# A change to a kernel

A Trainium2 kernel in Tile. Each change is traced through the code before it is run; then its result is given, and at the end why.

## The inputs

From the reference program:

~~~python
D_MODEL = 2048
BATCH = 1
SEQ = 128
DEPTH = 2
DEC_BATCH = 1
DEC_SEQ = 128
PAST_LEN = 128
GRID_W = 64
HEAD_DIM = 64
SHORT_W = 3
ATT_WIDTH = 3 * D_MODEL // 8
N_ATT_HEADS = ATT_WIDTH // HEAD_DIM
N_KV_HEADS = N_ATT_HEADS // 3
ATT_GROUP = N_ATT_HEADS // N_KV_HEADS
ATT_KV = N_KV_HEADS * HEAD_DIM
WINDOW = 128
BLOCK = 128
ROPE_THETA = 10000.0
NEG_INF = -1e30
HY_CH = D_MODEL // 4
HY_ORDER = 2
HY_N_FILT = HY_ORDER - 1
HY_BANDS = 16
HY_EMB = 1 + 2 * HY_BANDS
HY_FFN = 64
HY_MOD_SHIFT = 0.05
HY_DECAY_MIN = -math.log(1e-2) / 1.5
HY_DECAY_MAX = -math.log(1e-2) / 0.3
RWKV_WIDTH = D_MODEL - ATT_WIDTH - HY_CH
N_RWKV_HEADS = RWKV_WIDTH // HEAD_DIM
DECAY_LORA = 96
AAA_LORA = 96
GATE_LORA = 256
RWKV_GN_EPS = 64e-5
MIX_WIDTH = ATT_WIDTH + HY_CH + RWKV_WIDTH
D_FF = 4 * D_MODEL
N_MOD = 6
RMS_EPS = 1e-6
IN_WIDTHS = (ATT_WIDTH, ATT_KV, ATT_KV, (HY_ORDER + 1) * HY_CH, 3 * RWKV_WIDTH,
             2 * DECAY_LORA, 2 * AAA_LORA, GATE_LORA)
~~~

The reference program's inputs, by name, type and shape:

~~~text
x_prompt: float32 [1, 128, 2048]
x_sample: float32 [1, 128, 2048]
cache_k: float32 [1, 2, 128, 4, 64]
cache_v: float32 [1, 2, 128, 4, 64]
state_rwkv: float32 [1, 2, 2, 12, 64, 64]
c: float32 [1, 2048]
c_ctx: float32 [2048]
ada_w: float32 [2, 2048, 12288]
ada_b: float32 [2, 12288]
norm_w: float32 [2, 4, 2048]
w_in: float32 [2, 2048, 5760]
w_out: float32 [2, 2048, 2048]
attn_sink: float32 [2, 12]
hy_short_w: float32 [2, 3, 1536]
hy_f1: float32 [2, 33, 64]
hy_b1: float32 [2, 64]
hy_f2: float32 [2, 64, 64]
hy_b2: float32 [2, 64]
hy_f3: float32 [2, 64, 1024]
hy_decay: float32 [2, 1024]
hy_skip: float32 [2, 1, 512]
rw_short_w: float32 [2, 3, 2304]
rw_w0: float32 [2, 2, 768]
rw_w_up: float32 [2, 2, 96, 768]
rw_a0: float32 [2, 2, 768]
rw_a_up: float32 [2, 2, 96, 768]
rw_g_up: float32 [2, 256, 768]
rw_k_k: float32 [2, 768]
rw_k_a: float32 [2, 768]
rw_r_k: float32 [2, 12, 64]
rw_gn_w: float32 [2, 768]
rw_gn_b: float32 [2, 768]
mlp_w1: float32 [2, 2048, 8192]
mlp_w2: float32 [2, 8192, 2048]
~~~

## The kernel

This version passes the check below. Parts that the changes do not touch are left out, as marked.

~~~python
# ... lines 1 to 6 stand in the diff
F32 = mybir.dt.float32
F32R = mybir.dt.float32r
BF16 = mybir.dt.bfloat16
U8 = mybir.dt.uint8
AF = mybir.ActivationFunctionType
ALU = mybir.AluOpType
AX = mybir.AxisListType
D = 2048
KT = 16
# ... lines 16 to 23 left out
TWO_PI = 2.0 * math.pi
MAGIC = 1.5 * 2.0 ** 23
C_Q, C_K, C_V, C_HY, C_R, C_WA, C_G = 0, 768, 1024, 1280, 2816, 5120, 5504
def _shape_constants():
    c = {}
    c["ident"] = np.eye(128)
# ... lines 30 to 35 left out
    for b in range(3):
        for h in range(2):
            o6[64 * h:64 * h + 64, 6 * b + 2 * b + h] = 1
            s6[2 * b + h, 128 * b + 64 * h:128 * b + 64 * h + 64] = 1
# ... lines 40 to 48 stand in the diff
    c["ropec"] = np.concatenate([np.cos(ar)] * 2 + [np.cos(ac)] * 2, 1)
    c["ropes"] = np.concatenate([-np.sin(ar), np.sin(ar), -np.sin(ac), np.sin(ac)], 1)
    th = 2 * math.pi * ((t[:, None] * t[None, :]) % 256) / 256.0
    alt = (-1.0) ** t
# ... lines 53 to 88 left out
CLASSES = ((128, "t0"), (512, "t1"), (1024, "k1"), (2112, "k2"), (4096, "k4"))
class Pools:
    def __init__(self, pool, caps=None):
        self.pool, self.n, self.caps = pool, 0, caps
    def __call__(self, shape, dt=F32, tag=None, bufs=None):
        self.n += 1
        name = f"{tag or self.pool.name}_{self.n}"
        if self.caps and not bufs:
            size = int(np.prod(shape[1:])) * {U8: 1, BF16: 2}.get(dt, 4)
            tag = next(c for n, c in CLASSES if size <= n)
            bufs = self.caps[tag]
# ... lines 100 to 122 stand in the diff
        self.dr = Pools(es.enter_context(tc.tile_pool(name="dr", bufs=1, space=bass.MemoryType.DRAM)))
        self.side = Side()
        self.adaq = deque()
# ... lines 126 to 129 left out
    def late(self, ins, back=8):
        if len(self.anchors) > back:
            self.tc.add_manual_dep(ins.ins, self.anchors[-1 - back],
                                   mybir.DependencyInfo(mybir.DependencyClass.Sync, mybir.DependencyReason.DATA), reason="late")
        return ins
    def wide(self, tag):
        t = [[self.sb([128, 1024], F32, tag=tag) for h in range(2)] for g in range(2)]
        return [[t[g][c // 2][:, (c % 2) * 512:(c % 2 + 1) * 512] for c in range(4)] for g in range(2)]
    def load(self, out, in_, back=8):
        return self.late(self.nc.gpsimd.dma_start(out, in_), back)
    def zero(self, ap, back=8):
        return self.late(self.nc.gpsimd.memset(ap, 0.0), back)
    def sm(self):
        return self.ps([128, 512], F32, tag="sm", bufs=self.o["sm_bufs"])
    def mm(self):
        return self.ps([128, 1024], F32, tag="mm", bufs=self.o["mm_bufs"])
    def cst(self, name):
        o, n = COFF[name]
        return self.const[:, o:o + n]
    def split(self, src, shape, tag, bufs=None):
        nc = self.nc
        hi = self.sb(shape, F32R, tag=tag + "h", bufs=bufs)
        lo = self.sb(shape, F32R, tag=tag + "l", bufs=bufs)
# ... lines 153 to 155 left out
    def wload(self, src, nk, ncol):
        nc = self.nc
        t = [self.sb([128, 1024], dt, tag=tag, bufs=self.o[key]) for dt, tag, key in
             ((F32, "wr", "raw"), (F32R, "wh", "hi"), (F32R, "wl", "lo"))]
        raw, hi, lo = (x[:, 0:nk * ncol] for x in t)
        v = lambda x: x.rearrange("p (k c) -> p k c", k=nk)
        nc.sync.dma_start(v(raw), src.rearrange("(k p) c -> p k c", p=128))
        nc.scalar.copy(hi, raw)
        nc.vector.tensor_sub(lo, raw, hi)
        return v(hi), v(lo)
    def setup(self):
        nc, sb, A = self.nc, self.sb, self.A
        self.const = sb([128, CONST.shape[1]], F32, tag="const", bufs=1)
        nc.scalar.dma_start(self.const[:], A["const"])
        self.masks = sb([128, MASKS.shape[1]], U8, tag="masks", bufs=1)
# ... lines 171 to 173 left out
        self.ident = self.cst("ident")
# ... lines 175 to 177 left out
        self.x = self.wide("x")
# ... lines 179 to 182 left out
        th = sb([32, 128], F32, tag="cth")
        nc.scalar.activation(th[:], crow[:], AF.Tanh, scale=0.5)
        nc.vector.scalar_tensor_tensor(th[:], th[:], 1.0, crow[:], op0=ALU.add, op1=ALU.mult)
# ... lines 186 to 195 stand in the diff
    def params(self, l):
        nc, sb, A = self.nc, self.sb, self.A
        P = type("P", (), {})()
        groups = [
            [("rwsw", A["rw_short_w"][l].rearrange("w (b p) -> (w b) p", p=128), 54),
             ("hysw", A["hy_short_w"][l].rearrange("w (b p) -> (w b) p", p=128), 36),
             ("w0", A["rw_w0"][l].rearrange("d (b p) -> (d b) p", p=128), 12),
             ("a0", A["rw_a0"][l].rearrange("d (b p) -> (d b) p", p=128), 12),
             ("kk", A["rw_k_k"][l].rearrange("(b p) -> b p", p=128), 6),
             ("ka", A["rw_k_a"][l].rearrange("(b p) -> b p", p=128), 6)],
            [("rk", A["rw_r_k"][l].rearrange("h k -> (h k)").rearrange("(b p) -> b p", p=128), 6),
             ("gw", A["rw_gn_w"][l].rearrange("(b p) -> b p", p=128), 6),
             ("gb", A["rw_gn_b"][l].rearrange("(b p) -> b p", p=128), 6),
             ("nw0", A["norm_w"][l, 0].rearrange("(b p) -> b p", p=128), 16),
             ("nw2", A["norm_w"][l, 2].rearrange("(b p) -> b p", p=128), 16)],
            [("ab", A["ada_b"][l].rearrange("(b p) -> b p", p=128), 96)],
        ]
        for i, gr in enumerate(groups):
            n = sum(r for _, _, r in gr)
            rows = sb([n, 128], F32, tag=f"prow{i}")
# ... lines 216 to 221 left out
            pv = sb([128, n], F32, tag=f"pv{i}", bufs=2)
            nc.scalar.copy(pv[:], ps[:, 0:n])
            o = 0
            for nm, ap, r in gr:
                setattr(P, nm, pv[:, o:o + r])
                o += r
        P.hw = sb([128, 24], F32, tag="phw", bufs=2)
        nc.vector.tensor_scalar_mul(P.hw[:, 0:12], P.w0, 0.5)
        nc.vector.tensor_scalar_mul(P.hw[:, 12:24], P.a0, 0.5)
        P.kc = sb([128, 12], F32, tag="pkc", bufs=2)
        nc.vector.tensor_scalar_mul(P.kc[:, 0:6], P.ka, 0.5)
        nc.vector.tensor_scalar(P.kc[:, 6:12], P.ka, -0.5, 1.0, op0=ALU.mult, op1=ALU.add)
        P.sink = sb([128, 2 * NH], F32, tag="psink", bufs=2)
        nc.gpsimd.dma_start(P.sink[:, 0:NH], A["attn_sink"][l].partition_broadcast(128))
        nc.vector.tensor_scalar_mul(P.sink[:, NH:], P.sink[:, 0:NH], -1.0)
        P.mod = {i: sb([128, KT, 2], F32, tag=f"mod{i}", bufs=2) for i in (0, 1, 3, 4)}
        P.gate = {i: self.dr([2, D], F32, tag=f"gate{l}_{i}") for i in (2, 5)}
# ... lines 239 to 281 stand in the diff
        for i in vecs:
            for cg in range(4):
                self.adaq.append(((l, i, cg), self.ada_group(l, P, i, cg)))
    def ada_step(self, n):
        while n > 0 and self.adaq:
            try:
                next(self.adaq[0][1])
# ... lines 289 to 294 stand in the diff
    def rstd(self, parts, n):
        nc, sb = self.nc, self.sb
        s = sb([128, 1], F32, tag="rs1")
# ... lines 298 to 303 left out
    def sumsq(self, src, dst):
        j = self.sb([128, 512], BF16, tag="junk")
        self.nc.scalar.activation(j[:], src, AF.Square, accum_out=dst)
# ... lines 307 to 309 left out
    def norm(self, P, parts, isc, ish):
        nc, sb = self.nc, self.sb
        act = [(sb([128, 4, 256], F32R, tag="acth"), sb([128, 4, 256], F32R, tag="actl")) for c in range(4)]
        rst = [self.rstd(parts[g][:], D) for g in range(2)]
        for c in range(4):
            for g in range(2):
# ... lines 316 to 318 left out
                pv = ps[:].rearrange("p (a b) -> p a b", a=4)
# ... lines 320 to 329 left out
                hi = act[c][0][:, :, g * 128:(g + 1) * 128]
# ... lines 331 to 333 left out
    def ws(self, act, w, widths, ps):
        nc = self.nc
        ncol = sum(widths)
        nk = 2 if ncol > 256 else 4
        for kq in range(KT // nk):
            hi, lo = self.wload(w[kq * nk * 128:(kq + 1) * nk * 128, :], nk, ncol)
            for kk in range(nk):
                k = kq * nk + kk
                hh, hl = act[k // 4][0][:, k % 4, :], act[k // 4][1][:, k % 4, :]
                c0 = 0
                for b, wd in enumerate(widths):
                    o = ps[0:wd, b * 256:(b + 1) * 256]
                    h, lw = hi[:, kk, c0:c0 + wd], lo[:, kk, c0:c0 + wd]
                    m = nc.tensor.matmul(o, lhsT=h, rhs=hh, start=(k == 0 and b % 2 == 0), stop=False, skip_group_check=True)
                    if b == 0 and kk == 0:
                        self.anchors.append(m.ins.name)
                    nc.tensor.matmul(o, lhsT=h, rhs=hl, start=False, stop=False, skip_group_check=True)
# ... lines 351 to 372 stand in the diff
        v = ps.rearrange("p (g t) -> p g t", g=2)
        u = self.sb([128, 2, 128], F32, tag=tag, bufs=bufs)
        nc.scalar.activation(u[:], v, AF.Copy, scale=wv[:, nb + b:nb + b + 1])
        nc.vector.scalar_tensor_tensor(u[:, :, 1:], v[:, :, :-1], wv[:, b:b + 1], u[:, :, 1:], op0=ALU.mult, op1=ALU.add)
        nc.vector.scalar_tensor_tensor(u[:, :, :-1], v[:, :, 1:], wv[:, 2 * nb + b:2 * nb + b + 1], u[:, :, :-1], op0=ALU.mult, op1=ALU.add)
        return u
    def sin_(self, ps, bias, tag):
        nc, sb = self.nc, self.sb
# ... lines 381 to 383 left out
        nc.vector.tensor_scalar(n[:], x[:], 1.0 / TWO_PI, MAGIC, op0=ALU.mult, op1=ALU.add)
        nc.vector.tensor_scalar_sub(n[:], n[:], MAGIC)
        p1 = float(np.float32(6.28125))
        p2 = float(np.float32(TWO_PI - p1))
        nc.vector.scalar_tensor_tensor(x[:], n[:], -p1, x[:], op0=ALU.mult, op1=ALU.add)
# ... lines 389 to 394 left out
    def hyena_filter(self, l):
        nc, sb, A = self.nc, self.sb, self.A
# ... lines 397 to 410 left out
        ps = self.sm()
# ... lines 412 to 414 left out
        ps = self.sm()
# ... lines 416 to 428 left out
        hs = sb([128, 512], F32, tag="hhs")
# ... lines 430 to 434 left out
        for i, (m, src) in enumerate((("cosm", hs), ("sinm", hd), ("cosn", hs))):
# ... lines 436 to 441 left out
    def hyena(self, l, P, g0, z):
        nc, sb = self.nc, self.sb
        pz = [self.sm(), self.sm()]
        H = []
        for i in range(3):
            h = sb([128, 512], F32, tag=f"hH{i}")
            self.load(h[:], self.H[l][i])
            H.append(h)
        for j in range(4):
            for g in range(2):
                nc.tensor.transpose(pz[g][:, j * 128:(j + 1) * 128], z[j][:, g, :], self.ident)
            yield
        Y = []
        for g in range(2):
            zt = sb([128, 512], F32, tag="hzt")
            nc.scalar.copy(zt[:], pz[g][:])
            pa, pb = self.sm(), self.sm()
            nc.tensor.matmul(pa[:], lhsT=self.cst("cosm"), rhs=zt[:], start=True, stop=True)
            nc.tensor.matmul(pb[:], lhsT=self.cst("fb"), rhs=zt[:], start=True, stop=True)
            ya = sb([128, 512], F32, tag="hya")
            yb = sb([128, 512], F32, tag="hyb")
            t = sb([128, 512], F32, tag="hyt")
            t2 = sb([128, 512], F32, tag="hyt")
            nc.vector.tensor_mul(ya[:], pa[:], H[0][:])
            nc.vector.tensor_mul(t[:], pb[:], H[1][:])
            yield
            nc.vector.tensor_mul(t2[:], pa[:], H[1][:])
            nc.vector.tensor_mul(yb[:], pb[:], H[2][:])
            yield
            nc.vector.tensor_sub(ya[:], ya[:], t[:])
            nc.vector.tensor_add(yb[:], yb[:], t2[:])
            Y.append((ya, yb))
            yield
        for j in range(4):
            ps = self.sm()
            for g in range(2):
                o = ps[:, g * 128:(g + 1) * 128]
                nc.tensor.matmul(o, lhsT=Y[g][0][:, j * 128:(j + 1) * 128], rhs=self.cst("ia"), start=True, stop=False)
                nc.tensor.matmul(o, lhsT=Y[g][1][:, j * 128:(j + 1) * 128], rhs=self.cst("ib"), start=False, stop=True)
            f = sb([128, 256], F32, tag=f"o{6 + j}")
            nc.vector.tensor_mul(f[:], ps[:, 0:256], g0[j][:].rearrange("p g t -> p (g t)"))
            self.oT[6 + j] = f[:]
            if "oT" in self.dbg:
                self.dbg["oT"](6 + j, f)
            yield
    def attention(self, l, P, qk, v):
        nc, sb, A, O = self.nc, self.sb, self.A, self.O
# ... lines 489 to 512 left out
        for g in range(2):
            src = qk[0] if g == 0 else rq
# ... lines 515 to 518 left out
            nk = 128 * (g + 1)
# ... lines 520 to 534 left out
            for par in range(2):
                o = 64 * par
                for b0, hpb in (((0, 4), (4, 2)), ((0, 2), (2, 2), (4, 2)))[g]:
# ... lines 538 to 557 left out
                    for j in range(hpb):
                        for i in range(g + 1):
                            nc.tensor.transpose(ps[:, j * nk + i * 128:j * nk + (i + 1) * 128], pe[:, j, i * 128:(i + 1) * 128], self.ident)
                    pT = sb([128, hpb, nk], F32, tag="apT")
                    nc.scalar.copy(pT[:].rearrange("p j n -> p (j n)"), ps[:, 0:hpb * nk])
                    po = self.sm()
                    for j, h in enumerate(heads):
# ... lines 565 to 568 left out
                    for j in range(0, hpb, 2):
                        nc.scalar.copy(oa[(b0 + j) // 2][o:o + 64, :, g * 128:(g + 1) * 128],
                                       po[o:o + 64, j * 128:(j + 2) * 128].rearrange("p (b t) -> p b t", b=2))
                    yield
        for b in range(6):
            self.oT[b] = oa[b // 2][:, b % 2, :]
    def rwkv_init(self):
# ... lines 576 to 581 stand in the diff
        P.tw = sb([96, 512], F32, tag="rtw")
        P.ad = sb([96, 512], F32, tag="rad")
        nc.scalar.activation(P.tw[:], ps_wa[0:96, 0:512], AF.Tanh)
        nc.scalar.copy(P.ad[:], ps_wa[0:96, 512:1024])
    def rwkv_gate(self, ps_g, P):
        nc, sb = self.nc, self.sb
        P.sg = sb([128, 512], F32, tag="rsg")
        nc.scalar.activation(P.sg[:], ps_g[:, 0:512], AF.Tanh, scale=0.5)
        nc.vector.tensor_scalar(P.sg[:], P.sg[:], 0.5, 0.5, op0=ALU.mult, op1=ALU.add)
    def rwkv_state(self, l, P, bt):
        nc, sb, A = self.nc, self.sb, self.A
        P.S0 = sb([128, 2, 3, 64], F32, tag="rS0")
        for d in range(2):
            s = sb([64, 6, 64], F32, tag="rs0")
            self.load(s[:], A["state_rwkv"][0, l, d, 6 * bt:6 * bt + 6].rearrange("h v k -> v h k"))
            ps = self.sm()
# ... lines 598 to 600 left out
    def rwkv_kk(self, P, bt, k):
        nc, sb = self.nc, self.sb
        ps = self.sm()
        for bi in range(3):
            b = 3 * bt + bi
            sq = sb([128, 256], F32, tag="rsq")
# ... lines 607 to 612 left out
        P.inv = sb([6, 256], F32, tag="rinv2")
        nc.vector.reciprocal(P.inv[:], inv[:])
        yield
    def rwkv_stage1(self, l, P, bt, bi, r, k, v):
        nc, sb, A, R = self.nc, self.sb, self.A, self.R
        b = 3 * bt + bi
        fl = lambda t: t[:].rearrange("p g t -> p (g t)")
        cs = slice(b * 128, (b + 1) * 128)
# ... lines 621 to 624 left out
        ps = self.sm()
        for g in range(2):
            nc.tensor.transpose(ps[:, g * 128:(g + 1) * 128], v[:, g, :], self.ident)
        vT = sb([128, 2, 128], F32, tag="rvT")
        nc.scalar.copy(fl(vT), ps[:, 0:256])
        ps = self.sm()
# ... lines 631 to 637 left out
        ps = self.sm()
# ... lines 639 to 650 left out
        I = sb([128, 4, 129], F32, tag="rI")
# ... lines 652 to 654 left out
        ps = self.sm()
        nc.tensor.matmul(ps[:, 0:256], lhsT=self.cst("sel6")[0:6, 128 * bi:128 * bi + 128], rhs=P.inv[:], start=True, stop=True)
        kk = sb([128, 256], F32, tag="rkk")
# ... lines 658 to 660 left out
        ps = self.sm()
# ... lines 662 to 672 left out
        ZR = sb([128, 2, 2, 2, 128], F32, tag="rZR")
        KB = sb([128, 2, 2, 2, 128], F32, tag="rKB")
        g2 = lambda a: a.rearrange("p (g t) -> p g t", g=2)
# ... lines 676 to 684 left out
        ps = self.sm()
        for d in range(2):
            kf = sb([128, 2, 128], F32, tag="rkf")
            sc = (E[:, 0, 128:129], I[:, 2, 0:1])[d]
            nc.scalar.activation(kf[:], KB[:, d, 0, :, :], AF.Copy, scale=sc)
            for i in range(2):
                nc.tensor.transpose(ps[:, (2 * d + i) * 128:(2 * d + i + 1) * 128], kf[:, i, :], self.ident)
        KBt = sb([128, 2, 2, 128], F32, tag="rKBt")
        nc.scalar.copy(KBt[:].rearrange("p d i c -> p (d i c)"), ps[:])
        S0 = sb([128, 2, 2, 64], F32, tag="rS0s")
        self.zero(S0[:])
        for d in range(2):
            sc = (I[:, 1, 0:1], E[:, 3, 128:129])[d]
            for h in range(2):
                hs = slice(64 * h, 64 * h + 64)
                nc.scalar.activation(S0[hs, d, h, :], P.S0[hs, d, bi, :], AF.Copy, scale=sc[hs])
        yield
# ... lines 702 to 790 stand in the diff
                ps = self.sm()
                for i in range(2):
                    n = 2 * j + i
                    nc.tensor.matmul(ps[:, i * 256:(i + 1) * 256], lhsT=XD[:, d, n, :], rhs=LA[d][:, n, :], start=True, stop=True)
                    if j == 0:
                        nc.tensor.matmul(pB[:, (2 * d + i) * 64:(2 * d + i + 1) * 64], lhsT=XD[:, d, n, :], rhs=KBt[:, d, 1, 64 * i:64 * i + 64], start=True, stop=True)
                nc.scalar.copy(LA[d][:, 2 * j:2 * j + 2, :].rearrange("p i t -> p (i t)"), ps[:])
# ... lines 798 to 803 stand in the diff
            for d in range(2):
                for gh in range(4):
# ... lines 806 to 812 stand in the diff
        for gh in range(4):
            for d in range(2):
                nc.tensor.matmul(ps[:, gh * 64:(gh + 1) * 64], lhsT=LA[d][:, gh, 128:256], rhs=W[:, 4 * d + gh, :], start=(d == 0), stop=(d == 1))
        nc.vector.tensor_add(Y[:].rearrange("p i v -> p (i v)"), Y[:].rearrange("p i v -> p (i v)"), ps[:, 0:256])
        ps = self.sm()
        for d in range(2):
            for h in range(2):
                o = ps[0:64, (2 * d + h) * 64:(2 * d + h + 1) * 64]
                hs = slice(64 * h, 64 * h + 64)
                nc.tensor.matmul(o, lhsT=vT[:, 0, hs], rhs=KBt[:, d, 0, hs], start=True, stop=False)
                nc.tensor.matmul(o, lhsT=W[:, 4 * d + h, :], rhs=Bp[:, 2 * d + h, :], start=False, stop=True)
        sf = sb([64, 2, 2, 64], F32, tag="rsf")
        nc.scalar.copy(sf[:].rearrange("p d h c -> p (d h c)"), ps[0:64, 0:256])
# ... lines 826 to 828 left out
    def rwkv_out(self, l, P, bt):
        nc, sb, A = self.nc, self.sb, self.A
        mean = sb([128, 3, 4], F32, tag="rmn")
        var = sb([128, 3, 4], F32, tag="rvr")
        Yc = []
        for bi in range(3):
            Y = P.st[3 * bt + bi][3]
            nc.vector.reduce_sum(mean[:, bi, :], Y[:], axis=AX.X)
            nc.vector.tensor_scalar_mul(mean[:, bi, :], mean[:, bi, :], 1.0 / 64)
            yc = sb([128, 4, 64], F32, tag="rYc")
            nc.vector.tensor_sub(yc[:], Y[:], mean[:, bi, :].unsqueeze(2).to_broadcast([128, 4, 64]))
            sq = sb([128, 4, 64], F32, tag="rYs")
            nc.scalar.activation(sq[:], yc[:], AF.Square)
            nc.vector.reduce_sum(var[:, bi, :], sq[:], axis=AX.X)
            Yc.append(yc)
            yield
        nc.scalar.activation(var[:], var[:], AF.Sqrt, scale=1.0 / 64, bias=self.eps[:, 1:2])
        nc.vector.reciprocal(var[:], var[:])
        for bi in range(3):
            b = 3 * bt + bi
            yc = Yc[bi]
            nc.vector.tensor_mul(yc[:], yc[:], var[:, bi, :].unsqueeze(2).to_broadcast([128, 4, 64]))
            ps = self.sm()
            for g in range(2):
                nc.tensor.transpose(ps[:, g * 128:(g + 1) * 128], yc[:, 2 * g:2 * g + 2, :].rearrange("p h v -> p (h v)"), self.ident)
            gu = sb([128, 2, 128], F32, tag="rgu")
            self.load(gu[:], A["rw_g_up"][l, :, b * 128:(b + 1) * 128].rearrange("(k p) c -> p k c", p=128))
            pg = self.sm()
            for k in range(2):
                nc.tensor.matmul(pg[:, 0:256], lhsT=gu[:, k, :], rhs=P.sg[:, k * 256:(k + 1) * 256], start=(k == 0), stop=(k == 1))
            t = sb([128, 256], F32, tag=f"o{10 + b}")
            nc.scalar.activation(t[:], ps[:, 0:256], AF.Identity, scale=P.gw[:, b:b + 1], bias=P.gb[:, b:b + 1])
            nc.vector.tensor_add(t[:], t[:], P.st[b][4][:])
            nc.vector.tensor_mul(t[:], t[:], pg[:, 0:256])
            self.oT[10 + b] = t[:]
            if "oT" in self.dbg:
# ... lines 865 to 873 stand in the diff
            yield from self.rwkv_stage1(l, P, bt, bi, u["r", b], u["k", b], u["v", b])
        yield from self.rwkv_invert(P)
        for bi in range(3):
            yield from self.rwkv_stage2(l, P, bt, bi)
# ... lines 878 to 883 stand in the diff
            acc -= n
            self.ada_step(n)
    def mixer(self, l, P, act):
        nc, sb, A = self.nc, self.sb, self.A
        W = A["w_in"][l]
        lhs = [(act[k // 4][0][:, k % 4, :], act[k // 4][1][:, k % 4, :]) for k in range(KT)]
        self.rwkv_init()
        self.oT = {}
        P.st = {}
        u = {}
        o = self.o
        ada = o.get("ada_mix", 1.0)
        ps = self.mm()
        self.run(self.ws(act, W[:, C_WA:C_WA + 384], [96] * 4, ps), 1, ada)
        self.rwkv_lora(ps, P)
        ps = self.mm()
        self.run(self.ws(act, W[:, C_G:C_G + 256], [128] * 2, ps), o.get("sh", 4), ada)
        self.rwkv_gate(ps, P)
        def rkv(bt):
            for i, nm in ((1, "k"), (0, "r"), (2, "v")):
                ps = self.mm()
                c0 = C_R + 768 * i + 384 * bt
                self.run(self.ws(act, W[:, c0:c0 + 384], [128] * 3, ps), o.get("sr", 3), ada)
                for bi in range(3):
# ... lines 908 to 926 stand in the diff
            c0 = C_HY + 512 * i
            self.run(self.ws(act, W[:, c0:c0 + 512], [128] * 4, ps), o.get("sh", 4), ada)
            hy.append([self.conv(ps[:, j * 256:(j + 1) * 256], P.hysw, 12, 4 * i + j, f"hu{i}") for j in range(4)])
# ... lines 930 to 967 stand in the diff
        parts = [sb([128, 4], F32, tag="ssx") for g in range(2)]
        rst = [self.rstd(ss[g][:], D) for g in range(2)]
        if last:
            out = [self.O["y_prompt"][0], self.O["y_sample"][0]]
        else:
            self.nx += 1
            dt = self.dr([2, 128, D], F32, tag=f"xd{self.nx}")
            out = [dt[0], dt[1]]
        for c in range(4):
            for g in range(2):
                s = slice(c * 512, (c + 1) * 512)
                gb = sb([128, 512], F32, tag="gb")
                self.late(nc.sync.dma_start(gb[:], P.gate[i][g, s].partition_broadcast(128)), 2)
                xo = sb([128, 512], F32, tag="xo")
                self.late(nc.sync.dma_start(xo[:], self.xd[g][:, s]), 2)
                a = acc[g][c]
# ... lines 984 to 986 left out
                if not last:
                    self.sumsq(a, parts[g][:, c:c + 1])
        self.x, self.xd = acc, out
        return parts
    def mlp(self, l, P, act):
        nc, sb, A = self.nc, self.sb, self.A
# ... lines 993 to 999 stand in the diff
            self.run(self.ws(act, W1[:, fg * 512:(fg + 1) * 512], [128] * 4, ps), 1, ada)
            fh = sb([128, 4, 256], F32R, tag="fh")
            fl = [sb([128, 256], F32R, tag="fl") for j in range(4)]
            for h in range(2):
# ... lines 1004 to 1007 left out
                hi = fh[:, 2 * h:2 * h + 2, :].rearrange("p a b -> p (a b)")
                nc.scalar.copy(hi, t[:])
                for j in range(2):
                    js = slice(j * 256, (j + 1) * 256)
                    nc.vector.tensor_sub(fl[2 * h + j][:], t[:, js], hi[:, js])
            for j in range(4):
                f[4 * fg + j] = (fh[:, j, :], fl[j][:])
# ... lines 1015 to 1021 stand in the diff
                    if c == 0:
                        nc.scalar.copy(a, s)
                    else:
                        nc.vector.tensor_add(a, a, s)
                    if c == n - 1:
                        self.sumsq(a, ss[g][:, cg:cg + 1])
# ... lines 1028 to 1038 left out
        return acc, ss
    def build(self):
        self.setup()
        P = [None] * DEPTH
        P[0] = self.params(0)
        self.ada_push(0, P[0], (1, 0))
        for l in range(DEPTH):
            self.side.add(self.hyena_filter(l))
        parts = [self.sb([128, 4], F32, tag="ssx") for g in range(2)]
        for g in range(2):
            for c in range(4):
                self.sumsq(self.x[g][c], parts[g][:, c:c + 1])
# ... lines 1051 to 1057 stand in the diff
            act = self.norm(p, parts, 1, 0)
            acc, ss = self.mixer(l, p, act)
            self.ada_until(l, 2)
            parts = self.residual(p, 2, acc, ss)
            self.ada_until(l, 3)
            act = self.norm(p, parts, 4, 3)
            if l + 1 < DEPTH:
# ... lines 1065 to 1071 stand in the diff
                self.ada_until(l + 1, 0)
_INS = ['x_prompt', 'x_sample', 'cache_k', 'cache_v', 'state_rwkv', 'c', 'c_ctx', 'ada_w', 'ada_b', 'norm_w',
        'w_in', 'w_out', 'attn_sink', 'hy_short_w', 'hy_f1', 'hy_b1', 'hy_f2', 'hy_b2', 'hy_f3', 'hy_decay', 'hy_skip',
        'rw_short_w', 'rw_w0', 'rw_w_up', 'rw_a0', 'rw_a_up', 'rw_g_up', 'rw_k_k', 'rw_k_a', 'rw_r_k',
# ... lines 1076 to 1078 left out
def kernel(**inputs):
    import concourse.bacc as _bacc
    import concourse.tile as _tile
    from concourse.bass_utils import run_bass_kernel_spmd as _run
    nc = _bacc.Bacc("TRN2", target_bir_lowering=False, num_devices=1)
    arrays, A, O = {}, {}, {}
    host = {n: np.ascontiguousarray(inputs[n]) for n in _INS}
    host["const"], host["masks"] = CONST, MASKS
    for name, a in host.items():
        arrays[f"in_{name}_dram"] = a
        A[name] = nc.dram_tensor(f"in_{name}_dram", a.shape, mybir.dt.from_np(a.dtype), kind="ExternalInput").ap()
# ... lines 1090 to 1096 left out
~~~

## The check

Each version is built for the chip and then run in the instruction-level simulator with its race detector on. The run must end, and the outputs must be finite and agree with the reference within bounds. A version can fail by a data race, a semaphore race, a deadlock, NaN or inf, wrong values, a read of memory that it has not written, or a refusal by the build. The simulator fills memory that was never written with NaN and refuses most reads of bytes that still belong to an earlier tile. Tile gives a tile its slot at its first write; tiles of one tag take their slots in the order in which the code first writes them, while other ready work may be reordered; a deadlock over slots is found when the kernel is built.

## Change 1, to the kernel above

~~~diff
--- before.py
+++ after.py
@@ -1,6 +1,7 @@
 import math
 from collections import deque
 from contextlib import ExitStack
+from itertools import chain
 import numpy as np
 import concourse.bass as bass
 from concourse import mybir
@@ -40,9 +41,9 @@
     c["ones6"] = o6
     c["sel6"] = s6
     sel = np.zeros((128, 2))
-    sel[[0, 2, 4], 0] = 1
-    sel[[1, 3, 4], 1] = 1
-    c["sel5"] = sel
+    for j in range(4):
+        sel[32 * j, 0] = sel[32 * j + 1, 1] = 1
+    c["selq"] = sel
     t = np.arange(128)
     fr = 10000.0 ** (-np.arange(0, 32, 2) / 32.0)
     ar, ac = (t // 64)[:, None] * fr, (t % 64)[:, None] * fr
@@ -100,23 +101,24 @@
         return self.pool.tile(list(shape), dt, tag=tag or name, name=name, bufs=bufs or 1)
 class Side:
     def __init__(self):
-        self.q = deque()
-    def add(self, g):
-        self.q.append(g)
+        self.q, self.now = [], 0.0
+    def add(self, *gens):
+        self.q.append([chain(*gens), 0.0])
     def step(self, n):
-        while n > 0 and self.q:
+        while n > 0:
+            e = next((e for e in self.q if e[1] <= self.now), None)
+            if e is None:
+                return False
             try:
-                next(self.q[0])
+                e[1] = self.now + (next(e[0]) or 0)
                 n -= 1
             except StopIteration:
-                self.q.popleft()
-    def drain(self):
-        while self.q:
-            self.step(1000)
+                self.q.remove(e)
+        return True
 class Kern:
     def __init__(self, tc, es, A, O, opts=None):
         self.tc, self.nc, self.A, self.O = tc, tc.nc, A, O
-        self.o = dict(mm_bufs=2, sm_bufs=4, raw=5, hi=3, lo=3, t0=16, t1=8, k1=27, k2=15, k4=20)
+        self.o = dict(mm_bufs=2, sm_bufs=3, raw=5, hi=3, lo=3, t0=16, t1=8, k1=27, k2=15, k4=20)
         self.o.update(opts or {})
         self.sb = Pools(es.enter_context(tc.tile_pool(name="sb", bufs=1)), {c: self.o[c] for _, c in CLASSES})
         self.ps = Pools(es.enter_context(tc.tile_pool(name="ps", bufs=1, space=bass.MemoryType.PSUM)))
@@ -186,10 +188,9 @@
         nc.vector.tensor_scalar_mul(th[:], th[:], 0.5)
         ps = self.sm()
         nc.tensor.transpose(ps[:, 0:32], th[:], self.ident[0:32, 0:32])
-        self.cs = sb([128, KT, 4], F32R, tag="cs")
-        src = ps[:, 0:32].rearrange("p (c k) -> p k c", c=2)
-        nc.scalar.copy(self.cs[:, :, 0:2], src)
-        nc.vector.tensor_sub(self.cs[:, :, 2:4], src, self.cs[:, :, 0:2])
+        self.cs = sb([128, KT, 32], F32, tag="cs", bufs=1)
+        nc.gpsimd.memset(self.cs[:], 0.0)
+        nc.scalar.copy(self.cs[:, :, 0:2], ps[:, 0:32].rearrange("p (c k) -> p k c", c=2))
         for c in range(4):
             for g in range(2):
                 nc.scalar.dma_start(self.x[g][c], self.xd[g][:, c * 512:(c + 1) * 512])
@@ -239,43 +240,43 @@
         return P
     def ada_group(self, l, P, i, cg):
         nc, sb, A = self.nc, self.sb, self.A
-        ps = self.ps([128, 512], F32, tag="ada", bufs=1) if self.o.get("ada_ps") else self.sm()
+        ps = self.ps([128, 512], F32, tag="ada", bufs=1)
         c0 = i * D + cg * 512
         for kq in range(8):
-            hi, lo = self.wload(A["ada_w"][l, kq * 256:(kq + 1) * 256, c0:c0 + 512], 2, 512)
-            for kk in range(2):
-                k = 2 * kq + kk
-                nc.tensor.matmul(ps[0:4, :], lhsT=self.cs[:, k, :], rhs=hi[:, kk, :], start=(k == 0), stop=False)
-                nc.tensor.matmul(ps[0:4, :], lhsT=self.cs[:, k, :], rhs=lo[:, kk, :], start=False, stop=(k == 15))
-            yield
-        rows = sb([5, 512], F32, tag="arow")
-        nc.scalar.copy(rows[0:4, :], ps[0:4, :])
+            t = sb([128, 2, 512], F32, tag="wr", bufs=self.o["raw"])
+            nc.sync.dma_start(t[:], A["ada_w"][l, kq * 256:(kq + 1) * 256, c0:c0 + 512].rearrange("(k p) c -> p k c", p=128))
+            if kq % 2 == 0:
+                w = [t]
+            else:
+                w.append(t)
+                for j in range(4):
+                    nc.tensor.matmul(ps[32 * j:32 * j + 32, :], lhsT=self.cs[:, 2 * (kq - 1) + j, :], rhs=w[j // 2][:, j % 2, :],
+                                     start=(kq == 1), stop=(kq == 7))
+            yield
+        rows = sb([128, 512], F32, tag="arow")
+        nc.scalar.copy(rows[:], ps[:])
+        sel = self.cst("selq")
         if i in (2, 5):
-            nc.gpsimd.dma_start(rows[4:5, :], A["ada_b"][l:l + 1, c0:c0 + 512])
-            nwb = sb([5, 512], F32, tag="anw")
-            nc.gpsimd.dma_start(nwb[:], A["norm_w"][l, 1 if i == 2 else 3, cg * 512:(cg + 1) * 512].partition_broadcast(5))
-            nc.vector.tensor_mul(rows[:], rows[:], nwb[:])
-            p2 = self.sm()
-            nc.tensor.matmul(p2[0:2, :], lhsT=self.cst("sel5")[0:5, :], rhs=rows[:], start=True, stop=True)
+            bn = sb([2, 2, 512], F32, tag="anw")
+            nc.gpsimd.dma_start(bn[:, 0, :], A["ada_b"][l, c0:c0 + 512].partition_broadcast(2))
+            nc.gpsimd.dma_start(bn[:, 1, :], A["norm_w"][l, 1 if i == 2 else 3, cg * 512:(cg + 1) * 512].partition_broadcast(2))
+            nc.tensor.matmul(ps[0:2, :], lhsT=sel, rhs=rows[:], start=True, stop=True)
             g2 = sb([2, 512], F32, tag="ag2")
-            nc.scalar.copy(g2[:], p2[0:2, :])
+            nc.vector.tensor_add(g2[:], ps[0:2, :], bn[:, 0, :])
+            nc.vector.tensor_mul(g2[:], g2[:], bn[:, 1, :])
             nc.gpsimd.dma_start(P.gate[i][:, cg * 512:(cg + 1) * 512], g2[:])
         else:
-            p2 = self.sm()
-            pv = p2[:, 0:16].rearrange("p (a b) -> p a b", b=4)
+            pv = ps[:, 0:8].rearrange("p (j c) -> p j c", c=2)
             for j in range(4):
-                nc.tensor.transpose(pv[:, j, :], rows[0:4, j * 128:(j + 1) * 128], self.ident[0:4, 0:4])
-            t = sb([128, 4, 4], F32, tag="amt")
-            nc.scalar.copy(t[:], pv)
-            s = sb([128, 4, 2], F32, tag="ams")
-            nc.vector.tensor_add(s[:], t[:, :, 0:2], t[:, :, 2:4])
+                nc.tensor.matmul(pv[:, j, :], lhsT=rows[:, j * 128:(j + 1) * 128], rhs=sel, start=True, stop=True)
             b = P.ab[:, 16 * i + 4 * cg:16 * i + 4 * cg + 4].unsqueeze(2).to_broadcast([128, 4, 2])
             dst = P.mod[i][:, 4 * cg:4 * cg + 4, :]
             if i in (0, 3):
-                nc.vector.tensor_add(dst, s[:], b)
+                nc.vector.tensor_add(dst, pv, b)
             else:
+                s = sb([128, 4, 2], F32, tag="ams")
                 nw = (P.nw0 if i == 1 else P.nw2)[:, 4 * cg:4 * cg + 4].unsqueeze(2).to_broadcast([128, 4, 2])
-                nc.vector.tensor_add(s[:], s[:], b)
+                nc.vector.tensor_add(s[:], pv, b)
                 nc.vector.scalar_tensor_tensor(dst, s[:], 1.0, nw, op0=ALU.add, op1=ALU.mult)
         yield
     def ada_push(self, l, P, vecs):
@@ -289,6 +290,14 @@
                 n -= 1
             except StopIteration:
                 self.adaq.popleft()
+    def drain(self, done=lambda: False):
+        while self.side.q and not done():
+            if not self.side.step(1):
+                if self.adaq:
+                    self.ada_step(1)
+                    self.side.now += 0.2
+                else:
+                    self.side.now = min(e[1] for e in self.side.q)
     def ada_until(self, l, i):
         while any(k[0] == l and k[1] == i for k, _ in self.adaq):
             self.ada_step(1)
@@ -351,22 +360,21 @@
                     nc.tensor.matmul(o, lhsT=lw, rhs=hh, start=False, stop=(k == KT - 1), skip_group_check=True)
                     c0 += wd
             yield
-    def as_(self, lhs, w, ncol, ps):
+    def as_(self, lhs, ks, w, ncol, ps):
         nc = self.nc
         nk = 2 if ncol > 256 else 4
-        n = len(lhs)
-        for k0 in range(0, n, nk):
-            hi, lo = self.wload(w[k0 * 128:(k0 + nk) * 128, :], nk, ncol)
+        for i0 in range(0, len(ks), nk):
+            hi, lo = self.wload(w[ks[i0] * 128:(ks[i0] + nk) * 128, :], nk, ncol)
             for kk in range(nk):
-                k = k0 + kk
+                first, last = i0 + kk == 0, i0 + kk == len(ks) - 1
                 for g in range(2):
-                    hh, hl = (a[:, g * 128:(g + 1) * 128] for a in lhs[k])
+                    hh, hl = (a[:, g * 128:(g + 1) * 128] for a in lhs[ks[i0 + kk]])
                     o = ps[:, g * 512:g * 512 + ncol]
-                    m = nc.tensor.matmul(o, lhsT=hh, rhs=hi[:, kk, :], start=(k == 0), stop=False)
+                    m = nc.tensor.matmul(o, lhsT=hh, rhs=hi[:, kk, :], start=first, stop=False)
                     if g == 0 and kk == 0:
                         self.anchors.append(m.ins.name)
                     nc.tensor.matmul(o, lhsT=hh, rhs=lo[:, kk, :], start=False, stop=False)
-                    nc.tensor.matmul(o, lhsT=hl, rhs=hi[:, kk, :], start=False, stop=(k == n - 1))
+                    nc.tensor.matmul(o, lhsT=hl, rhs=hi[:, kk, :], start=False, stop=last)
             yield
     def conv(self, ps, wv, nb, b, tag, bufs=None):
         nc = self.nc
@@ -576,6 +584,13 @@
         R = self.R = type("R", (), {})()
         ar = self.sb([128, 1024], F32, tag="rMA", bufs=1)
         self.zero(ar[:], 0)
+        if not hasattr(self, "dout"):
+            self.dout = self.dr([2, 12, 128, 128], F32, tag="rdout")
+            for d in range(2):
+                for i in range(0, 12, 4):
+                    nc = self.nc
+                    self.late(nc.gpsimd.dma_start(self.dout[d, i:i + 4].rearrange("i s t -> s i t"), ar[:, 0:512].rearrange("p (i t) -> p i t", i=4)))
+        R.dout = self.dout
         R.MA = [[ar[:, 512 * d + 256 * i:512 * d + 256 * i + 256] for i in range(2)] for d in range(2)]
     def rwkv_lora(self, ps_wa, P):
         nc, sb = self.nc, self.sb
@@ -702,89 +717,90 @@
         LA = [sb([128, 4, 256], F32, tag="rLA") for d in range(2)]
         for d in range(2):
             self.zero(LA[d][:])
-        pG = self.sm()
-        pY = self.sm()
+        G = sb([128, 2, 4, 64], F32, tag="rG")
+        Y = sb([128, 4, 64], F32, tag="rY")
         mk = [self.masks[:, 0:256], self.masks[:, 256:512]]
         for g in range(2):
-            MAs = {}
-            for h in range(2):
-                hs = slice(64 * h, 64 * h + 64)
+            for d in range(2):
+                ps = [self.sm() for h in range(2)]
+                for i in range(2):
+                    for h in range(2):
+                        hs = slice(64 * h, 64 * h + 64)
+                        nc.tensor.matmul(ps[h][:, i * 256:(i + 1) * 256], lhsT=KB[hs, d, g, i, :],
+                                         rhs=ZR[hs, d, g, :, :].rearrange("p i t -> p (i t)"), start=True, stop=True)
+                for h in range(2):
+                    nc.vector.copy_predicated(R.MA[d][h], mk[d], ps[h][:, 0:256])
+                    nc.vector.copy_predicated(LA[d][:, 2 * g + h, :], mk[d], ps[h][:, 256:512])
+                yield
+            pg = self.sm()
+            first = True
+            for i in range(2):
                 for d in range(2):
-                    zr = ZR[hs, d, g, :, :].rearrange("p i t -> p (i t)")
-                    ps = self.sm()
-                    for i in range(2):
-                        nc.tensor.matmul(ps[:, i * 256:(i + 1) * 256], lhsT=KB[hs, d, g, i, :], rhs=zr, start=True, stop=True)
-                    MA = MAs[h, d] = R.MA[d][h]
-                    nc.vector.copy_predicated(MA, mk[d], ps[:, 0:256])
-                    nc.vector.copy_predicated(LA[d][:, 2 * g + h, :], mk[d], ps[:, 256:512])
-                    yield
-            for i, pp in ((0, pG), (1, pY)):
-                for d in range(2):
-                    o = pp[:, (2 * d + g) * 128:(2 * d + g + 1) * 128] if i == 0 else pp[:, g * 128:(g + 1) * 128]
-                    new = i == 0 or d == 0
+                    o = pg[:, d * 128:(d + 1) * 128] if i == 0 else pg[:, 256:384]
                     if g == 1:
-                        nc.tensor.matmul(o, lhsT=ZR[:, d, 1, i, :], rhs=S0[:, d, :, :].rearrange("p h v -> p (h v)"), start=new, stop=False, skip_group_check=True)
+                        nc.tensor.matmul(o, lhsT=ZR[:, d, 1, i, :], rhs=S0[:, d, :, :].rearrange("p h v -> p (h v)"), start=first, stop=False, skip_group_check=True)
+                        first = False
                     for h in range(2):
-                        nc.tensor.matmul(o[:, 64 * h:64 * h + 64], lhsT=MAs[h, d][:, 128 * i:128 * i + 128], rhs=vT[:, g, 64 * h:64 * h + 64],
-                                         start=(new and g == 0 and h == 0), stop=(i == 0 or d == 1), skip_group_check=True)
+                        nc.tensor.matmul(o[:, 64 * h:64 * h + 64], lhsT=R.MA[d][h][:, 128 * i:128 * i + 128], rhs=vT[:, g, 64 * h:64 * h + 64],
+                                         start=first, stop=(i == 0 or d == 1), skip_group_check=True)
+                        first = False
+            nc.scalar.copy(G[:, :, 2 * g:2 * g + 2, :], pg[:, 0:256].rearrange("p (d h v) -> p d h v", d=2, h=2))
+            nc.scalar.copy(Y[:, 2 * g:2 * g + 2, :], pg[:, 256:384].rearrange("p (h v) -> p h v", h=2))
             yield
         pD = self.sm()
         for i in range(4):
             nc.tensor.transpose(pD[:, i * 128:(i + 1) * 128], LA[1][:, i, 0:128], self.ident)
         DT = sb([128, 4, 128], F32, tag="rDT")
         nc.scalar.copy(DT[:].rearrange("p i t -> p (i t)"), pD[:])
-        G = sb([128, 8, 64], F32, tag="rG")
-        nc.scalar.copy(G[:].rearrange("p i v -> p (i v)"), pG[:])
-        Y = sb([128, 4, 64], F32, tag="rY")
-        nc.scalar.copy(Y[:].rearrange("p i v -> p (i v)"), pY[:, 0:256])
-        for q in range(4):
-            qs = slice(32 * q, 32 * q + 32)
-            r0 = 12 * q + 4 * bi
-            self.dma_s(R.din[r0:r0 + 4].rearrange("i s t -> s i t"), LA[0][qs, :, qs])
-            self.dma_s(R.din[48 + r0:48 + r0 + 4].rearrange("i s t -> s i t"), DT[qs, :, qs])
+        nc.gpsimd.dma_start(R.din[0, 4 * bi:4 * bi + 4].rearrange("i s t -> s i t"), LA[0][:, :, 0:128])
+        nc.gpsimd.dma_start(R.din[1, 4 * bi:4 * bi + 4].rearrange("i s t -> s i t"), DT[:])
         yield
         for q in range(4):
             qs = slice(32 * q, 32 * q + 32)
             for d in range(2):
                 nc.gpsimd.memset(LA[d][qs, :, qs], 0.0)
         P.st[b] = (vT, KBt, G, Y, bv, LA)
-    def dma_s(self, out, in_):
-        self.nc.gpsimd.dma_start(out, in_)
     def rwkv_invert(self, P):
         nc, sb, R = self.nc, self.sb, self.R
         X0 = sb([112, 1024], F32, tag="rX")
         self.zero(X0[32:64, :])
-        for d in range(2):
-            self.dma_s(X0[64 * d:64 * d + 48, :], R.din[48 * d:48 * d + 48].rearrange("i s t -> i (s t)"))
-        yield
+        yield self.o.get("w0", 2)
+        for d in range(2):
+            for q in range(4):
+                qs = slice(32 * q, 32 * q + 32)
+                r0 = 64 * d + 12 * q
+                nc.sync.dma_start(X0[r0:r0 + 12, :].rearrange("i (s t) -> i s t", s=32), R.din[d, :, qs, qs])
+        yield self.o.get("w1", 2)
         X = X0[:].rearrange("p (j i) -> p j i", j=32)
+        ni = self.o.get("ni", 3)
         for k in range(1, 31):
             n = 31 - k
             t = sb([112, 256], F32, tag="rkt")
             tv = t[:, 0:k * n].rearrange("p (j i) -> p j i", j=k)
             nc.vector.tensor_mul(tv, X[:, 0:k, k:k + 1].to_broadcast([112, k, n]), X[:, k:k + 1, k + 1:].to_broadcast([112, k, n]))
             nc.vector.tensor_add(X[:, 0:k, k + 1:], X[:, 0:k, k + 1:], tv)
-            if k % 3 == 0:
-                yield
+            if k % ni == 0:
+                yield self.o.get("wi", 1)
         Xo = sb([112, 1024], F32, tag="rXo")
         self.zero(Xo[32:64, :])
         nc.vector.tensor_copy(Xo[0:48, :].rearrange("p (i j) -> p i j", i=32), X[0:48].rearrange("p j i -> p i j"))
         nc.vector.tensor_copy(Xo[64:112, :], X0[64:112, :])
         nc.gpsimd.memset(Xo[:, 0:1024:33], 1.0)
-        self.dma_s(R.dout[:].rearrange("i s t -> i (s t)"), Xo[:])
-        yield
+        yield self.o.get("w2", 1)
+        for d in range(2):
+            for q in range(4):
+                qs = slice(32 * q, 32 * q + 32)
+                r0 = 64 * d + 12 * q
+                nc.sync.dma_start(R.dout[d, :, qs, qs], Xo[r0:r0 + 12, :].rearrange("i (s t) -> i s t", s=32))
+        yield self.o.get("w3", 2)
     def rwkv_stage2(self, l, P, bt, bi):
         nc, sb, R = self.nc, self.sb, self.R
         b = 3 * bt + bi
         vT, KBt, G, Y, bv, LA = P.st[b]
         XD = sb([128, 2, 4, 128], F32, tag="rXD")
-        self.zero(XD[:])
-        for d in range(2):
-            for q in range(4):
-                qs = slice(32 * q, 32 * q + 32)
-                r0 = 64 * d + 12 * q + 4 * bi
-                self.dma_s(XD[qs, d, :, qs], R.dout[r0:r0 + 4].rearrange("i s t -> s i t"))
-        yield
+        for d in range(2):
+            nc.sync.dma_start(XD[:, d, :, :], R.dout[d, 4 * bi:4 * bi + 4].rearrange("i s t -> s i t"))
+        yield self.o.get("w4", 2)
         pB = self.sm()
         for d in range(2):
             for j in range(2):
@@ -798,6 +814,7 @@
                 yield
         Bp = sb([128, 4, 64], F32, tag="rBp")
         nc.scalar.copy(Bp[:].rearrange("p i c -> p (i c)"), pB[:, 0:256])
+        G = G[:].rearrange("p d i v -> p (d i) v")
         W = G
         for it in range(3):
             ps = self.sm()
@@ -806,7 +823,7 @@
                     i = 4 * d + gh
                     nc.tensor.matmul(ps[:, i * 64:(i + 1) * 64], lhsT=LA[d][:, gh, 0:128], rhs=W[:, i, :], start=True, stop=True)
             W2 = sb([128, 8, 64], F32, tag="rW")
-            nc.vector.tensor_add(W2[:].rearrange("p i v -> p (i v)"), G[:].rearrange("p i v -> p (i v)"), ps[:])
+            nc.vector.tensor_add(W2[:], G, ps[:].rearrange("p (i v) -> p i v", i=8))
             W = W2
             yield
         ps = self.sm()
@@ -865,9 +882,10 @@
                 self.dbg["oT"](10 + b, t)
             yield
     def rwkv_batch(self, l, P, bt, u):
+        while any((n, b) not in u for n in "rkv" for b in range(3 * bt, 3 * bt + 3)):
+            yield 1
         self.rwkv_state(l, P, bt)
-        self.R.din = self.dr([96, 32, 32], F32, tag=f"rdin{l}{bt}")
-        self.R.dout = self.dr([112, 32, 32], F32, tag=f"rdout{l}{bt}")
+        self.R.din = self.dr([2, 12, 128, 128], F32, tag="rdin")
         yield from self.rwkv_kk(P, bt, {b: u["k", b] for b in range(3 * bt, 3 * bt + 3)})
         for bi in range(3):
             b = 3 * bt + bi
@@ -878,6 +896,7 @@
     def run(self, gen, side=0, ada=0.0):
         acc = 0.0
         for _ in gen:
+            self.side.now += 1
             self.side.step(side)
             acc += ada
             n = int(acc)
@@ -908,19 +927,20 @@
                     b = 3 * bt + bi
                     u[nm, b] = self.conv(ps[:, bi * 256:(bi + 1) * 256], P.rwsw, 18, 6 * i + b, "ru_" + nm)
         rkv(0)
-        self.side.add(self.rwkv_batch(l, P, 0, u))
+        self.side.add(self.rwkv_batch(l, P, 0, u), self.rwkv_out(l, P, 0), self.rwkv_batch(l, P, 1, u), self.rwkv_out(l, P, 1))
+        if o.get("early"):
+            rkv(1)
         qk = [sb([128, 1024], F32, tag="aqk") for g in range(2)]
         v = [sb([128, 256], F32, tag="av") for g in range(2)]
         for c0, n in ((0, 512), (512, 512), (1024, 256)):
             ps = self.mm()
-            self.run(self.as_(lhs, W[:, c0:c0 + n], n, ps), o.get("sq", 3), ada)
+            self.run(self.as_(lhs, range(KT), W[:, c0:c0 + n], n, ps), o.get("sq", 3), ada)
             for g in range(2):
                 dst = qk[g][:, c0:c0 + n] if c0 < 1024 else v[g][:]
                 nc.scalar.copy(dst, ps[:, g * 512:g * 512 + n])
         self.side.add(self.attention(l, P, qk, v))
-        self.side.add(self.rwkv_out(l, P, 0))
-        rkv(1)
-        self.side.add(self.rwkv_batch(l, P, 1, u))
+        if not o.get("early"):
+            rkv(1)
         hy = []
         for i in (1, 2, 0):
             ps = self.mm()
@@ -930,38 +950,30 @@
             if i == 2:
                 for j in range(4):
                     nc.vector.tensor_mul(hy[1][j][:], hy[1][j][:], hy[0][j][:])
-        self.side.q.appendleft(self.hyena(l, P, hy[2], hy[1]))
-        if True:
-            while any(k not in self.oT for k in range(10)):
-                self.side.step(1)
-        oS = {}
-        def split_out(ks):
-            for k in ks:
-                if k % 4 == 0:
-                    self.os = [sb([128, 4, 256], F32R, tag="osh"), sb([128, 4, 256], F32R, tag="osl")]
-                h, lw = (t[:, k % 4, :] for t in self.os)
+        self.side.add(self.hyena(l, P, hy[2], hy[1]))
+        acc = self.wide("acc")
+        ss = [sb([128, 4], F32, tag="sso") for g in range(2)]
+        phases = ([0, 1, 2, 3, 4, 5, 10, 11], [6, 7, 8, 9], [12, 13, 14, 15])
+        for ph, ks in enumerate(phases):
+            self.drain(lambda: all(k in self.oT for k in ks))
+            lh = {}
+            for n, k in enumerate(ks):
+                if n % 4 == 0:
+                    hl = [sb([128, 4, 256], F32R, tag=t) for t in ("osh", "osl")]
+                h, lw = lh[k] = [t[:, n % 4, :] for t in hl]
                 nc.scalar.copy(h, self.oT[k])
                 nc.vector.tensor_sub(lw, self.oT[k], h)
-                oS[k] = (h, lw)
-        split_out(range(10))
-        Wo = A["w_out"][l]
-        acc = self.wide("acc")
-        for cg in range(4):
-            ps = self.mm()
-            self.run(self.as_([oS[k] for k in range(10)], Wo[0:1280, cg * 512:(cg + 1) * 512], 512, ps), o.get("so", 6), ada)
-            for g in range(2):
-                nc.scalar.copy(acc[g][cg], ps[:, g * 512:(g + 1) * 512])
-        self.side.add(self.rwkv_out(l, P, 1))
-        self.side.drain()
-        split_out(range(10, 16))
-        ss = [sb([128, 4], F32, tag="sso") for g in range(2)]
-        for cg in range(4):
-            ps = self.mm()
-            self.run(self.as_([oS[k] for k in range(10, 16)], Wo[1280:, cg * 512:(cg + 1) * 512], 512, ps), 0, ada)
-            for g in range(2):
-                a = acc[g][cg]
-                nc.vector.tensor_add(a, a, ps[:, g * 512:(g + 1) * 512])
-                self.sumsq(a, ss[g][:, cg:cg + 1])
+            for cg in range(4):
+                ps = self.mm()
+                self.run(self.as_(lh, ks, A["w_out"][l][:, cg * 512:(cg + 1) * 512], 512, ps), o.get("so", 6), ada)
+                for g in range(2):
+                    a, s = acc[g][cg], ps[:, g * 512:(g + 1) * 512]
+                    if ph == 0:
+                        nc.scalar.copy(a, s)
+                    else:
+                        nc.vector.tensor_add(a, a, s)
+                    if ph == 2:
+                        self.sumsq(a, ss[g][:, cg:cg + 1])
         return acc, ss
     def residual(self, P, i, acc, ss, last=False):
         nc, sb = self.nc, self.sb
@@ -993,7 +1005,7 @@
         W1, W2 = A["mlp_w1"][l], A["mlp_w2"][l]
         acc = self.wide("acc")
         ss = [sb([128, 4], F32, tag="sso") for g in range(2)]
-        ada = self.o.get("ada_mlp", 0.4)
+        ada = self.o.get("ada_mlp", 0.3)
         f = {}
         def m1(fg):
             ps = self.mm()
@@ -1015,7 +1027,7 @@
         def m2(c, n):
             for cg in range(4):
                 ps = self.mm()
-                self.run(self.as_([f[16 * c + k] for k in range(16)], W2[c * 2048:(c + 1) * 2048, cg * 512:(cg + 1) * 512], 512, ps), 1, ada)
+                self.run(self.as_([f[16 * c + k] for k in range(16)], range(KT), W2[c * 2048:(c + 1) * 2048, cg * 512:(cg + 1) * 512], 512, ps), 1, ada)
                 for g in range(2):
                     a = acc[g][cg]
                     s = ps[:, g * 512:(g + 1) * 512]
@@ -1051,7 +1063,7 @@
         while self.adaq:
             self.ada_step(1)
             self.side.step(1)
-        self.side.drain()
+        self.drain()
         for l in range(DEPTH):
             p = P[l]
             self.ada_push(l, p, (2, 4, 3, 5))
@@ -1065,7 +1077,7 @@
                 P[l + 1] = self.params(l + 1)
                 self.ada_push(l + 1, P[l + 1], (1, 0))
             acc, ss = self.mlp(l, p, act)
-            self.side.drain()
+            self.drain()
             self.ada_until(l, 5)
             parts = self.residual(p, 5, acc, ss, last=(l == DEPTH - 1))
             if l + 1 < DEPTH:
~~~

### Trace

1. The hunks, in order.
 - `sel5` becomes `selq` [128,2], rows 32j and 32j+1.
 - `Side` holds `[chain, ready time]` pairs. `sm_bufs` goes 4 to 3.
 - `cs` becomes F32 [128,16,32], bufs=1, zeroed, with columns 0:2 filled.
 - `ada_group` uses its own PSUM tag `ada`, raw tiles `wr` and column tiles 32j.
 - `drain` moves to `Kern`. `as_` takes a list `ks`.
 - `rwkv_init` adds the DRAM tile `rdout` and zeroes it. `rdin` is now [2,12,128,128], one tag for all batches.
 - Stage 1: `pG`/`pY` become `pg` per g, copied into `G`/`Y`. Invert and stage 2 DMAs use full 128x128 matrices with diagonal blocks.
 - Mixer: one rwkv chain, hyena added last, output projection in three phases.
 - `ada_mlp` becomes 0.3, and calls to `drain` are renamed.

2. PSUM space. `mm` is [128,1024] F32, 4 KiB, so 2 banks x 2 = 4. `sm` is 3 and `ada` is 1. The total is 8 of 8 banks, so it fits.

3. SBUF. `cs` was 256 B in a shared class and is now 2048 B on its own. `anw` becomes [2,2,512], 4096 B, an existing k4 slot. Growth is 2 KiB. The classes sum to about 147 KB and wr/wh/wl to 45 KB, but the widths of `CONST` and the unseen tags are not printed. No total can be formed.

4. Are the ada operands right? For kq=1, `w` holds tiles for k=0,1 and k=2,3. j=0..3 uses `cs[:, 0+j]` and `w[j//2][:, j%2]`: k=0,1,2,3. For kq=7, 2*6+j gives 12..15. Each writes `ps[32j:32j+32]` with `start=(kq==1)`. The Trainium skill's PSUM page says the flag clears the bank only on the quadrants written, so j=1 does not disturb j=0. It also allows different column tiles in one bank. Thirty of the 32 rows are zeros from the memset, so `rows` is written on all 128 partitions.

5. Second use of `ps`. `nc.scalar.copy(rows[:], ps[:])` reads it before the `selq` matmul overwrites 0:2 or columns 0:8; the tile history orders both. `selq` sums rows 32j and 32j+1 into the two columns. Gate: (sum + b) * nw equals the old product-then-sum. Vector adds take one PSUM input each. `bn` is written by both DMAs before it is read. This closes.

6. Does `pg` accumulate correctly? g=0: the first matmul (i=0,d=0,h=0) has start=True and clears the bank on all four quadrants. The other columns then have clear bits and overwrite; columns 256:384 take d=0, then d=1 adds. g=1: the ZR matmul at d=0 starts, MA adds, and d=1 finds clear bits. No second start occurs. `G` index 4d+2g+h matches the old `(2d+g)*128`.

7. Row tiles. `ps[0]` is fed only by partitions 0:64 and `ps[1]` only by 64:128, in separate banks. The two row tiles of one (g, d) pair do not share a bank.

8. Diagonal blocks. Stage 1 writes `din[d, 4bi:4bi+4]` for bi=0..2, covering i=0..11 over all s,t. Invert reads `din[d,:,qs,qs]` into rows 64d+12q..+12; q=3,d=1 gives 100..111 of 112. Rows 32:64 are zeroed first and 36..47 overwritten, tracked on `X0`. Row order 12q+4bi+i is unchanged.

9. Who writes `dout` off the diagonal? `rwkv_init` stores `ar[:, 0:512]`, zero at that point, in groups i=0,4,8 for both d: all 12 matrices. Later writes touch only diagonal blocks, so `XD` is complete without its memset. Layer 1 keeps the same tile through `self.dout`. Later predicated writes to `ar` wait on those DMAs through the tile history. `rdin` is a new tile in each batch, and the chain keeps batch users sequential.

10. `as_` indices. ks=[0..5,10,11] with nk=2 gives pairs (0,1),(2,3),(4,5),(10,11), each contiguous in `w_out`. For `range(KT)` with 256 columns nk=4, last i0=12. start falls on the first and stop on the last. Phase 0 copies, the others add, and phase 2 squares: all 16 k are counted once.

11. Can `drain` call `min` on an empty list? That needs the last generator to end inside `step(1)` with `adaq` empty. In the mixer phases hyena and `rwkv_out` set the awaited `oT` key before a `yield`, so `done` ends the loop first, and if attention ends inside `drain`, hyena is still queued behind it; later runs exhaust the leftovers. In `build`, the preceding loop makes 8 groups x 9 yields = 72 side steps while the two filters run. The filters' yields are partly left out, yet the visible loop is three long; ending there looks likely.

12. Can three `sm` slots deadlock? At hyena's first yield in g=0, `pz[1]`, `pa`, `pb` are held; `pa` is freed by the first write of `t2` (k2). If stage 2 were traced in that gap, its `ps` would need a slot and `W2` (k2) would precede `t2` in tag order: a cycle. Does the schedule put it there? Hyena steps only when the rwkv chain waits and attention is done. Rough counts: the qkv, rkv(1) and hyena projections advance `now` by 20+24+24=68. Batch 0 takes about 48, and batch 1's stage 1 about 10 more. Batch 1 is then in inversion (about 17 units) when hyena is added.

13. Inversion allocates only `rkt` (k1) and k4 tiles, no `sm`. With six steps per unit hyena's 15 steps need about three units. In `drain`, `now` stands still while hyena is ready, so it runs without rwkv between. The gap is avoided by these counts, though stage 1's yields are partly left out. This remains the main risk.

14. k4 in phase 0: acc 4, os 4, LA 6, X0, Xo, XD: 17 of 20. Phase 1 adds 2 while the older os tiles retire, and `anw` 1.

15. Weighing: values, flags and first writers all close. The riskiest access is `XD` reading `dout` without a memset, closed by the store of `ar[:, 0:512]` for i=0,4,8. A slot deadlock is possible but the counts steer around it. Forecast: it passes.

Verdict before the run: it passes the check (chance of passing: 69 in 100).

### Result

The version passed the check.

## Why change 1 passed

A near version deadlocked:

~~~text
DeadlockException: Deadlock detected!
Tile ada_254_6172 (needed by I-6195, InstMatmult from kernel.py::253) is waiting for a slot of tag 'ada' of pool 'ps' (bufs=1); all of that tag's slots are held by ada_232_5636.
Tile hH0_952_5971 (needed by I-5972, InstDMACopy from kernel.py::141) is waiting for a slot of tag 'k2' of pool 'sb' (bufs=15); all of that tag's slots are held by osh_938_5917, osh_940_5923, osh_942_5929, osh_944_5935, osl_939_5918, osl_941_5924, osl_943_5930, osl_945_5936, rG_727_4367, rG_771_4681, rG_807_4948, rKBt_723_4355, rKBt_767_4669, rKBt_803_4936, rsg_230_1181.
[cut]
~~~

From that version to this one:

~~~diff
--- before.py
+++ after.py
@@ -929,5 +929,6 @@
         rkv(0)
         self.side.add(self.rwkv_batch(l, P, 0, u), self.rwkv_out(l, P, 0), self.rwkv_batch(l, P, 1, u), self.rwkv_out(l, P, 1))
-        rkv(1)
+        if o.get("early"):
+            rkv(1)
         qk = [sb([128, 1024], F32, tag="aqk") for g in range(2)]
         v = [sb([128, 256], F32, tag="av") for g in range(2)]
@@ -939,4 +940,6 @@
                 nc.scalar.copy(dst, ps[:, g * 512:g * 512 + n])
         self.side.add(self.attention(l, P, qk, v))
+        if not o.get("early"):
+            rkv(1)
         hy = []
         for i in (1, 2, 0):
@@ -955,10 +958,10 @@
             self.drain(lambda: all(k in self.oT for k in ks))
             lh = {}
-            for k in ks:
-                if k % 2 == 0:
-                    h, lw = (sb([128, 2, 256], F32R, tag=t) for t in ("osh", "osl"))
-                nc.scalar.copy(h[:, k % 2, :], self.oT[k])
-                nc.vector.tensor_sub(lw[:, k % 2, :], self.oT[k], h[:, k % 2, :])
-                lh[k] = (h[:, k % 2, :], lw[:, k % 2, :])
+            for n, k in enumerate(ks):
+                if n % 4 == 0:
+                    hl = [sb([128, 4, 256], F32R, tag=t) for t in ("osh", "osl")]
+                h, lw = lh[k] = [t[:, n % 4, :] for t in hl]
+                nc.scalar.copy(h, self.oT[k])
+                nc.vector.tensor_sub(lw, self.oT[k], h)
             for cg in range(4):
                 ps = self.mm()
~~~

The place that could most easily break is slot class `k2`: 15 slots for tiles of 1025 to 2112 B, by `CLASSES`. The near version split the outputs into `[128, 2, 256]` F32R tiles, 2048 B each. Phase 0 has eight ks, so it makes four pairs, 8 tiles. With three `rG`, three `rKBt` and `rsg` that is 15, exactly the holders in the message, and `hH0` (2048 B) finds no slot.

The rest of the cycle is likely this: the copy that reads `ada_232` writes `arow`, which is 2048 B and so also `k2`, and its first write comes after `hH0` in tag order; `ada_254`'s matmul then waits for the one `ada` slot, and the raw tiles loaded for its group keep the `wr` slots that the projection matmuls need, which would free the `osh`/`osl` tiles.

Here `if n % 4 == 0` with `sb([128, 4, 256], F32R, tag=t)` makes four tiles of 4096 B, which go to `k4` (20 slots). The other seven holders leave eight `k2` slots for hyena, `arow` and `ag2`. The move of `rkv(1)` behind attention also shifts which rwkv tiles are live then; no run of either edit alone is shown. The deciding rule is in the code: `tag = next(c for n, c in CLASSES if size <= n)`, with the slot counts in `caps`.

On a chip. No chip run of this version is shown, and a pass in the simulator leaves that open.

The trace in hindsight. The forecast was right. Step 14 is nearest the deciding place: it puts `os 4` in `k4` and its sum of 17 of 20 holds, but no step counts `k2`, the class that ran out. Step 8, "36..47 overwritten": q=2 also covers rows 32..35, so 32..47. Step 11, "72 side steps": a last pass pops the final group without a yield, so 73. Step 13, "hyena's 15 steps": 4 + 6 + 4 gives 14 yields. Steps 11 to 13 rested partly on left-out yields. The pass settles for the build the empty `min` and the `sm` slot cycle.

To carry over. When a change resizes or reorders tiles in pools classed by byte size, count the live tiles of every class they enter or leave, at the point where a queued generator makes its next first write.
